# A change to a kernel

A Trainium2 kernel in raw Bass. Each change is traced through the code before it is run; then its result is given, and at the end why.

## The inputs

From the reference program:

~~~python
D_MODEL = 2048
BATCH = 1
SEQ = 256
DEPTH = 1
DEC_BATCH = 8
DEC_SEQ = 1
PAST_LEN = 1024
PAGE_SIZE = 128
EPS = 1e-6
NEG_INF = -1e30
F32 = jnp.float32
POOL_WINDOWS = (2, 4, 8, 16)
POOL_GROUP = D_MODEL // 8
POOL_WIDTH = POOL_GROUP * len(POOL_WINDOWS)
POOL_HIST = max(POOL_WINDOWS) - 1
DIL_CONFIGS = ((128, 1), (512, 4), (2048, 16))
N_DIL = len(DIL_CONFIGS)
DIL_HEAD_DIM = 128
DIL_HEADS = D_MODEL // 256
DIL_WIDTH = DIL_HEADS * DIL_HEAD_DIM
DIL_BLOCK = 128
GLA_HEADS = 4
GLA_KEY_WIDTH = D_MODEL // 2
GLA_VAL_WIDTH = D_MODEL
GLA_DK = GLA_KEY_WIDTH // GLA_HEADS
GLA_DV = GLA_VAL_WIDTH // GLA_HEADS
GLA_RANK = 16
GLA_TAU = 16.0
GLA_CHUNK = 64
N_BRANCH = 3
COL_SIZES = (POOL_WIDTH,) + (DIL_WIDTH,) * (3 * N_DIL) + (GLA_KEY_WIDTH, GLA_KEY_WIDTH, GLA_VAL_WIDTH, GLA_VAL_WIDTH, GLA_RANK, N_BRANCH * D_MODEL)
N_IN = sum(COL_SIZES)
REL_BUCKETS = 32
REL_MAX_DIST = 2048
N_REL_HEADS = N_DIL * DIL_HEADS
MEM_LEN = 256
X_HEADS = 4
D_FF = 11 * D_MODEL // 4
~~~

The reference program's inputs, by name, type and shape:

~~~text
x_prompt: float32 [1, 256, 2048]
x_sample: float32 [8, 1, 2048]
state_pool: float32 [1, 8, 15, 1024]
cache_dil1_kv: float32 [1, 8, 128, 2, 8, 128]
cache_dil2_kv: float32 [1, 8, 512, 2, 8, 128]
cache_dil3_kv: float32 [1, 8, 1024, 2, 8, 128]
state_gla: float32 [1, 8, 4, 256, 512]
cache_mem_kv: float32 [1, 8, 256, 2, 4, 256]
state_ffn_conv: float32 [1, 8, 2, 11264]
mem_prompt: float32 [1, 256, 2048]
rel_bias: float32 [32, 24]
norm_mix_pre: float32 [1, 2048]
norm_mix_post: float32 [1, 2048]
w_in: float32 [1, 2048, 22544]
pool_w: float32 [1, 4, 256, 256]
pool_scale: float32 [1, 1024]
gla_w_a2: float32 [1, 16, 1024]
gla_b_a: float32 [1, 1024]
gla_norm: float32 [1, 2048]
w_br_pool: float32 [1, 1024, 2048]
w_br_dil: float32 [1, 1024, 2048]
w_br_gla: float32 [1, 2048, 2048]
w_mix_out: float32 [1, 2048, 2048]
norm_x_pre: float32 [1, 2048]
norm_x_post: float32 [1, 2048]
norm_mem: float32 [1, 2048]
w_xq: float32 [1, 2048, 1024]
w_xkv: float32 [1, 2048, 2048]
w_xo: float32 [1, 1024, 2048]
norm_ffn_pre: float32 [1, 2048]
norm_ffn_post: float32 [1, 2048]
w_up: float32 [1, 2048, 11264]
conv_w: float32 [1, 3, 11264]
conv_b: float32 [1, 11264]
w_down: float32 [1, 5632, 2048]
~~~

## The kernel

This version passes the check below. Parts that the changes do not touch are left out, as marked.

~~~python
from contextlib import ExitStack
import numpy as np
import concourse.bass as bass
from concourse import mybir
from concourse.alu_op_type import AluOpType as ALU
F32 = mybir.dt.float32
F32R = mybir.dt.float32r
ACT = mybir.ActivationFunctionType
AX = mybir.AxisListType
ds = bass.ds
P = 128
D = 2048
# ... lines 13 to 51 left out
    def at(self, name, body=0):
        return self.sem, body * self.n + (self.n + self.names.index(name) + 1)
# ... lines 54 to 73 left out
    def before(self, b, i=0):
        return self.evac[b], i * self.outs.count(b) + (self.base[b] + 1)
def build(nc, A):
    with ExitStack() as ctx:
# ... lines 78 to 85 left out
        def at(name, shape, off, dt=F32):
            return nc.alloc_sbuf_tensor_at(name, shape, dtype=dt, offset=off, align_bytes=8)
        TB = T * 4
        W_RAW, W_HI, W_LO = (region(RING * SLOT * 4) for _ in range(3))
        R_HH, R_HL = (region(KB * TB) for _ in range(2))
        R_YH, R_YL = (region(FH * TB) for _ in range(2))
        R_M = region(KB * TB)
        R_X = region(KB * TB)
        R_CONST = region(512 * 2 + 2048)
# ... lines 95 to 105 left out
        ident = at("identity", [P, P], R_CONST)
# ... lines 107 to 223 left out
        bank = [ctx.enter_context(nc.psum_tensor(f"bank{b}", [P, 512], F32)) for b in range(8)]
# ... lines 225 to 282 left out
        G_SET = steps("gpsimd_setup", "ident0 ident ones neg stat keep1 keep apart rows0")
# ... lines 284 to 295 left out
        A_GT = steps("scalar_gla_tail", " ".join(f"sd{b}_{t}" for b in range(NS) for t in range(2))
                     + " om0 om1 om2 om3 os sq root yh0 yh1 yh2 yh3")
        V_GT = steps("vector_gla_tail", "qm " + " ".join(f"sn{b}_{t}" for b in range(NS) for t in range(2))
# ... lines 299 to 311 left out
        V_PO = steps("vector_pool", "pos cinv " + " ".join(
            (f"l{g - 1} ua{g - 1} ub{g - 1} " if g else "") + " ".join(f"w{g}_{k}" for k in range(g + 1))
# ... lines 314 to 364 left out
        def x_names(names):
            return " ".join(f"{n}_{h}" for slot in X_SLOTS for w, h in slot for n in names.get(w, "").split())
# ... lines 367 to 374 left out
        xc_in = [[sem(f"mem_cache_{n}_{half}_loaded") for half in ("first", "second")] for n in "abc"]
# ... lines 376 to 393 left out
        P_Y = steps("tensor_y", "c0 c1 c2 c3 c4 " + " ".join(f"y{c}" for c in range(4)))
        A_Y = steps("scalar_y", " ".join(f"y{c} z{c}" for c in range(4)))
        V_Y = steps("vector_y", "c0 c1 c2 c3 c4 " + " ".join(f"y{c}" for c in range(4)))
# ... lines 397 to 468 left out
        def turn(out, in_, rows):
            return nc.tensor.transpose(out, in_, ident[0:rows, 0:rows])
# ... lines 471 to 490 left out
        def _(sp):
# ... lines 492 to 619 left out
            for c in range(4):
                sp.wait_ge(*V_Y.at(f"y{c}"))
# ... lines 622 to 628 left out
        def _(pool):
            for s, n in credits:
                pool.sem_inc(s, n)
            nc.gpsimd.memset(ident[:, :], 0.0).then_inc(G_SET("ident0"), 1)
            pool.wait_ge(*G_SET.at("ident0"))
            nc.gpsimd.affine_select(out=ident[:, :], in_=ident[:, :], compare_op=ALU.not_equal, fill=1.0, base=0,
                                    pattern=[[-1, P]], channel_multiplier=1).then_inc(G_SET("ident"), 1)
# ... lines 636 to 771 left out
            for kind, h, user in (("v", 2, 1), ("k", 3, 2)):
                for half in range(2):
                    pool.wait_ge(*V_X.at(f"k{4 * half + 3}_{user}"))
# ... lines 775 to 787 left out
            pool.wait_ge(*V_Y.at("c4"))
# ... lines 789 to 793 left out
        def _(act):
# ... lines 795 to 907 left out
            def gla_tail(k, h):
                if k < 5:
                    for b in TAIL_SEQS[k]:
                        act.wait_ge(ss_in[b // 2 % 3], state_count(b // 2, h))
                        for t in range(2):
                            st = pair_state(b)[:, t, :]
                            nc.scalar.activation(st, st, ACT.Copy, scale=la[:, ds(h * 2 + t, 1), NP + b])\
                                .then_inc(A_GT(f"sd{b}_{t}"), 1)
# ... lines 916 to 1171 left out
            def x_piece(w, h):
# ... lines 1173 to 1175 left out
                if w == "sc":
# ... lines 1177 to 1179 left out
                    for m in range(2):
                        nc.scalar.activation(xp[:, m, :], bank[XP_BANKS[h]][:, m * NP:(m + 1) * NP], ACT.Exp, scale=1.0 / 16,
                                             bias=xst[:, 2 + m:3 + m], accum_out=xst[:, 4 + m:5 + m])\
                            .then_inc(A_X(f"e{m}_{h}"), 1)
# ... lines 1184 to 1202 left out
                if w == "po":
# ... lines 1204 to 1206 left out
                    for c in range(4):
                        rows = slice(32 * c, 32 * c + NS)
                        copy(xom[rows, :], bank[3][rows, 0:NP]).then_inc(A_X(f"om{c}_{h}"), 1)
# ... lines 1210 to 1255 left out
                        .then_inc(A_N[1](f"hi{t}"), 1)
                if c:
                    squares(c - 1)
            squares(7)
            act.wait_ge(*V_N[1].at("var2"))
            nc.scalar.activation(rstd[:, :], rstd[:, :], ACT.Sqrt).then_inc(A_N[1]("root2"), 1)
            for half, (up, up_e, down, down_e) in enumerate(PH_FFN):
                def conv(p, S, V, j, i, n, hi_first=False):
                    kind, q = j % 2, j // 2
                    col = half * FH + kind * FT
                    if hi_first:
                        split_hi(act, p, j, i)
                    if kind:
                        act.wait_ge(*V.at(f"u{j - 1}", i))
                        g = cg[:, q, :]
                        nc.scalar.activation(g, g, ACT.Gelu_apprx_tanh).then_inc(S(f"g{q}"), 1)
                    if V is V_F[half]:
                        before = V.at(f"lo{q}", i - 1)
                    else:
                        before = V_F[half].at("lo0", 6)
                    act.wait_ge(*before)
                    act.wait_ge(*p.saved(j, i))
                    c = (cg, cv)[kind][:, q, :]
                    nc.scalar.activation(c, sqr[:, j % 3, :], ACT.Identity, scale=param(PC_CW + 176 + col, n),
                                         bias=param(PC_CB + col, n)).then_inc(S(f"c{j}"), 1)
                    copy(unew[:, ds(n + col, 1), :], sqr[:, j % 3:j % 3 + 1, NP - 2:T]).then_inc(S(f"n{j}"), 1)
                    if kind:
                        act.wait_ge(*V.at(f"m{q}", i))
                        copy(y_hi[:, ds(n, 1), :], cv[:, q:q + 1, :]).then_inc(S(f"hi{q}"), 1)
                    if not hi_first:
                        split_hi(act, p, j, i)
                for j in range(6):
                    conv(up, A_F[half], V_F[half], j, 0, j // 2, half == 0 and j < 2)
                with act.Fori(1, 7) as i:
                    for j in range(6):
                        conv(up, A_F[half], V_F[half], j, i, i * 3 + j // 2)
                for j in range(2):
                    conv(up_e, A_FE[half], V_FE[half], j, 0, 21)
                def down_tile(p, S, k, i, n):
                    for r in range(2):
                        act.wait_ge(projected, p.c(2 * k + r, i) + 1)
                        if r and half == 0:
                            copy(merged[:, ds(n, 1), :], bank[p.outs[k]][:, None, 0:T]).then_inc(evac[p.outs[k]], 1)
                        if more(p, 2 * k + r, i):
                            split_hi(act, p, 2 * k + r, i)
                        if r and half == 1:
                            act.wait_ge(*p.saved(k, i))
                            act.wait_ge(*(V_OUT["down"].at(f"acc{k}", i - 1) if S == "down" else V_OUT["down"].at("acc0", 4)))
                            nc.scalar.activation(sqr[:, k:k + 1, :], merged[:, ds(n, 1), :], ACT.Square)\
                                .then_inc(A_OUT[S](f"sq{k}"), 1)
                with act.Fori(0, 4) as i:
                    for k in range(3):
                        down_tile(down, "down", k, i, i * 3 + k)
                for k in range(3):
                    down_tile(down, "down", k, 4, 12 + k)
                down_tile(down_e, "down_end", 0, 0, 15)
            norm(2, None)
            for c in range(4):
                act.wait_ge(*P_Y.at(f"y{c}"))
                copy(ytok[:, 0, c * 512:c * 512 + 512], bank[(3, 6)[c % 2]][:, :]).then_inc(A_Y(f"y{c}"), 1)
                copy(ytok_s[:, c * 512:c * 512 + 512], bank[(5, 0)[c % 2]][0:NS, :]).then_inc(A_Y(f"z{c}"), 1)
        @block.tensor
        def _(pe):
            pe.wait_ge(*G_SET.at("ident"))
            pe.wait_ge(par_loaded, 14 * 16)
            for g, (rows, c0) in enumerate([(P, 0), (104, P), (88, 232), (88, 320), (88, 408)]):
                mm = turn(bank[7][:, c0:c0 + rows], prow[0:rows, g, :], rows)
            mm.then_inc(P_SET("par"), 1)
            pe.wait_ge(bias_loaded, 32)
            pe.wait_ge(*G_SET.at("neg"))
            for g in range(3):
                nc.tensor.matmul(bank[3 + g][0:8, 0:383], relx[:, 8 * g:8 * g + 8], onehot[:, 383 * g:383 * g + 383],
                                 start=True, stop=True).then_inc(P_SET(f"tz{g}"), 1)
            off = 3 * 383
            at0 = 0
            for g in range(3):
                nc.tensor.matmul(bank[6][0:8, at0:at0 + DSLOTS[g]], relx[:, 8 * g:8 * g + 8],
                                 onehot[:, off + at0:off + at0 + DSLOTS[g]], start=True, stop=True)
                at0 += DSLOTS[g]
            for g in range(3):
# ... lines 1336 to 1341 stand in the diff
                return product(pe, PH_GA, 0, 0, 0, [H_BLOCKS[n]], first=n == 0, fresh=n == 0, last=n == KB - 1)
            for t in range(KB):
                if t == 0:
                    pe.wait_ge(*A_SET.at("sx2"))
                    pe.wait_ge(*V_SET.at("sx1"))
                if t < 4:
                    pe.wait_ge(*V_SET.at(("tz0", "tz1", "tz2", "sb")[t]))
                else:
                    pe.wait_ge(*V_SET.at(f"lo{t - 5}" if t > 4 else "par"))
                out = bank[3 + t % 5]
                turn(out[:, 0:P], xtok[:, 0, t * P:t * P + P], P)
                turn(out[:, P:NP], xtok[:, 1, t * P:t * P + P], P)
                turn(out[:, NP:T], xtok_s[:, t * P:t * P + P], NS).then_inc(P_SET(f"x{t}"), 1)
                if t >= 5:
                    gate_block(t - 5)
            for n in range(KB - 5, KB):
                mm = gate_block(n)
            mm.then_inc(projected, 1)
            def gla_head(h, tail):
                p = PH_GLA
                for j in range(12):
                    product(pe, p, j, j, h, H_BLOCKS).then_inc(projected, 1)
                    tail(j)
                    if j == 4:
                        pe.wait_ge(*V_GLA.at("ke1_1", h))
                        for m in range(2):
                            for t in range(2):
                                mm = turn(bank[3][:, m * NP + t * P:m * NP + t * P + P], g_kh[:, t, m * P:m * P + P], P)
                        mm.then_inc(P_GLA("t_kh"), 1)
                    if j == 5:
                        pe.wait_ge(*p.saved(3, h))
                        pe.wait_ge(*A_GLA.at("o0", h - 1))
                        for m in range(2):
                            for t in range(2):
                                nc.tensor.matmul(bank[4][:, m * P:m * P + P], g_kt[:, t, m * P:m * P + P],
                                                 g_qt[:, t, m * P:m * P + P], start=t == 0, stop=t == 1)
                        for m in range(2):
                            for t in range(2):
                                c = m * P + 64
                                mm = nc.tensor.matmul(bank[4][0:64, c:c + 64], g_kx[:, t, m, :],
                                                      g_qt[:, t, c:c + 64], start=t == 0, stop=t == 1)
                        mm.then_inc(P_GLA("a"), 1)
                    if j == 8:
                        pe.wait_ge(*p.saved(7, h))
                        pe.wait_ge(*V_GLA.at("S1_1", h - 1))
                        for m in range(2):
                            for v in range(4):
                                mm = turn(bank[6 + m][:, v * P:v * P + P], g_vT[:, v, m * P:m * P + P], P)
                            mm.then_inc(P_GLA(f"t_v{m}"), 1)
                        pe.wait_ge(*V_GT.at("var", h - 1))
                        for v in range(4):
                            mm = turn(bank[5][0:NS, v * P:v * P + P], g_vT[:, v, NP:T], P)
                        mm.then_inc(P_GLA("t_vs"), 1)
                    def intra(m, name):
                        for v in range(4):
                            mm = nc.tensor.matmul(bank[4 + m][:, v * P:v * P + P], g_vtok[:, m, v * P:v * P + P],
                                                  g_at[:, m, :], start=v == 0, stop=False, skip_group_check=True)
                        mm.then_inc(P_GLA(name), 1)
                    def inter(name):
                        for v in range(4):
                            for t in range(2):
                                mm = nc.tensor.matmul(bank[5][:, v * P:v * P + P], g_S[:, t, v * P:v * P + P],
                                                      g_qt[:, t, P:NP], start=False, stop=v == 3 and t == 1,
                                                      skip_group_check=True)
                        mm.then_inc(P_GLA(name), 1)
                    def update(m, name):
                        for t in range(2):
                            mm = nc.tensor.matmul(bank[6 + t][:, :], g_khtok[:, m, t * P:t * P + P], g_vtok[:, m, :],
                                                  start=True, stop=True)
                        mm.then_inc(P_GLA(name), 1)
                    if j == 9:
                        pe.wait_ge(*V_GLA.at("vtok1", h))
                        pe.wait_ge(*G_GLA.at("mask", h))
                        intra(0, "o0a")
                        update(0, "u0")
                    if j == 10:
                        pe.wait_ge(*A_GLA.at("vs", h))
                        intra(1, "o1a")
                        pe.wait_ge(*V_GLA.at("S0_1", h))
                        inter("i1")
# ... lines 1422 to 1500 left out
            def dil_tail(k, h, last=False):
# ... lines 1502 to 1527 left out
                if k == 6:
                    pe.wait_ge(*V_DT.at("sn", h))
                    for g in range(3):
                        n = DSLOTS[g]
                        mm = nc.tensor.matmul(bank[7][0:n, NS * g:NS * g + NS], ssamp[:, g * P:g * P + n],
                                              ident[0:NS, 0:NS], start=True, stop=True)
# ... lines 1534 to 1665 left out
            def spread(h, n):
# ... lines 1667 to 1671 left out
                mm.then_inc(P_X(f"sp{n}_{h}"), 1)
            def x_piece(w, h):
# ... lines 1674 to 1702 left out
                if w in ("ka", "kb"):
                    for n in ((0, 1) if w == "ka" else (2, 3)):
                        if n < 2:
                            pe.wait_ge(*V_X.at(f"ql_{h}"))
                            if h:
                                pe.wait_ge(*V_X.at(f"k{2 * n + 5}_{h - 1}"))
                        else:
                            pe.wait_ge(*V_X.at(f"k{2 * (n - 2) + 1}_{h}"))
                        spread(h, n)
                if w == "sm":
                    pe.wait_ge(*V_X.at(("ql_0", "ql_2", "ql_2", "ql_3")[h]))
                    pe.wait_ge(*V_X.at(f"k7_{h}"))
                    if h:
                        pe.wait_ge(*A_X.at(("qt_2", "ps_1", "pt_2")[h - 1]))
                    for mt in range(2):
                        mm = turn(bank[7][0:NS, mt * P:mt * P + P], xsct[:, mt, :], P)
                    mm.then_inc(P_X(f"sct_{h}"), 1)
                if w == "ps":
                    pe.wait_ge(*V_X.at(f"sn_{h}"))
                    for mt in range(2):
                        mm = nc.tensor.matmul(bank[7][:, 256 + mt * NS:264 + mt * NS], ssx[:, mt * P:mt * P + P],
                                              ident[0:NS, 0:NS], start=True, stop=True)
                    mm.then_inc(P_X(f"ps_{h}"), 1)
                if w == "po":
                    pe.wait_ge(*A_X.at(f"ps_{h}"))
                    pe.wait_ge(*(A_X.at(("pt_1", "xo_1", "pt_3")[h - 1]) if h else V_XT.at("x12")))
                    for half in range(2):
                        pe.wait_ge(*x_loaded_cache("v", h, half))
                    for b in range(NS):
                        for mt in range(2):
                            r = 32 * (2 * (b % 2) + mt)
                            mm = nc.tensor.matmul(bank[3][r:r + NS, 0:NP], xps[:, mt, b, :], x_buffer("v", h)[:, b, mt, :],
                                                  start=b < 2, stop=b >= NS - 2)
                    mm.then_inc(P_X(f"po_{h}"), 1)
                if w == "pv":
                    pe.wait_ge(*A_X.at(f"om3_{h}"))
                    if h == 0:
                        pe.wait_ge(*V_X.at("sel"))
                    for t in range(2):
                        mm = nc.tensor.matmul(bank[3][:, 272 + t * NS:280 + t * NS], xom[:, t * P:t * P + P], xsel[:, :],
                                              start=True, stop=True)
                    mm.then_inc(P_X(f"pv_{h}"), 1)
                if w == "oo":
                    pe.wait_ge(*V_KV.at(f"t{9 + 2 * h}"))
                    pe.wait_ge(*A_X.at(f"pt_{h}"))
                    pe.wait_ge(*V_X.at(("k7_3", "k7_3", "ol_0", "ol_1")[h]))
                    for t in range(2):
                        for mt in range(2):
                            e0 = h * NP + t * P
                            mm = nc.tensor.matmul(bank[O_BANKS[h]][:, t * NP:(t + 1) * NP], kvtok2[:, mt, e0:e0 + P],
                                                  xpT[h][:, mt, :], start=mt == 0, stop=mt == 1)
                    mm.then_inc(P_X(f"o_{h}"), 1)
            def xo_part(p, j, r, i, k0, n, **how):
                return product(pe, p, j, 2 * j + r, i, over(o_hi, o_lo, n, r * P + k0 * 2 * P, k0, 2 * P), fresh=r == 0,
                               first=k0 == 0, last=k0 + n == 8, **how)
            for u, work in enumerate(X_SLOTS):
                if u < 8:
                    product(pe, PH_XQ, u, u, 0, H_BLOCKS, each=None if u else lambda n: V_N[0].at(f"lo{n}"))\
                        .then_inc(projected, 1)
                    if u < KA:
                        kv_turn(u)
                elif u - 8 < KB - KA:
                    product(pe, PH_KB, u - 8, u - 8, 0, MEM_BLOCKS, cols=NP).then_inc(projected, 1)
                    if u > 8:
                        kv_turn(u - 9 + KA)
                elif u - 8 == KB - KA:
                    kv_turn(KB - 1)
                for w, h in work:
                    x_piece(w, h)
                if u == X_EARLY:
                    for j, r in ((0, 0), (0, 1), (1, 0)):
                        xo_part(PH_XO, j, r, 0, 0, 6, each=lambda n: V_X.at(f"ols_{n // 2}"))
            def xo_slot(p, j, i):
                for r in range(2):
                    mm = xo_part(p, j, r, i, 0, 8)
                mm.then_inc(projected, 1)
            pe.wait_ge(*V_X.at("ols_3"))
            for r in range(2):
                mm = xo_part(PH_XO, 0, r, 0, 6, 2)
            mm.then_inc(projected, 1)
            xo_part(PH_XO, 1, 0, 0, 6, 2)
            xo_part(PH_XO, 1, 1, 0, 0, 8).then_inc(projected, 1)
            xo_slot(PH_XO, 2, 0)
            with pe.Fori(1, 2) as i:
                for j in range(3):
                    xo_slot(PH_XO, j, i)
            xo_slot(PH_XO_E, 0, 0)
            pe.wait_ge(hr_in, 16)
            for c in range(4):
                for r in range(4):
# ... lines 1793 to 1798 stand in the diff
                pe.wait_ge(*A_N[1].at(f"q{t}"))
                nc.tensor.matmul(bank[7][r:r + 32, 0:T], ones[:, 0:32], square(t), start=t < 4, stop=t >= KB - 4)\
                    .then_inc(P_N[1](f"s{t}"), 1)
            def up_block(j, n):
                return product(pe, PH_FFN[0][0], j, j, 0, [H_BLOCKS[n]], fresh=n == 0, first=n == 0, last=n == KB - 1)
            LAG = 10
            pe.wait_ge(*V_N[1].at("var"))
            for n in range(KB):
                pe.wait_ge(*V_N[1].at(f"lo{n}"))
                for j in range(2):
                    mm = up_block(j, n)
                    if n == KB - 1:
                        mm.then_inc(projected, 1)
                if n >= 5:
                    square_sum(n - 5)
                if n >= LAG:
                    up_block(2, n - LAG)
            for t in range(KB - 5, KB):
                square_sum(t)
            for n in range(KB - LAG, KB):
                if n == KB - LAG + 2:
                    pe.wait_ge(*V_N[1].at("four"))
                    nc.tensor.matmul(bank[7][:, 0:T], ones[:, :], acc[:, :], start=True, stop=True).then_inc(P_N[1]("all"), 1)
                mm = up_block(2, n)
            mm.then_inc(projected, 1)
            for half, (up, up_e, down, down_e) in enumerate(PH_FFN):
                for j in range(0 if half else 3, 6):
                    product(pe, up, j, j, 0, H_BLOCKS).then_inc(projected, 1)
                with pe.Fori(1, 7) as i:
                    for j in range(6):
                        product(pe, up, j, j, i, H_BLOCKS).then_inc(projected, 1)
                for j in range(2):
                    product(pe, up_e, j, j, 0, H_BLOCKS).then_inc(projected, 1)
                def down_slot(p, k, r, i):
                    product(pe, p, 2 * k + r, k, i, over(y_hi, y_lo, FH // 2, 0, r * FH // 2), first=r == 0,
                            last=r == 1).then_inc(projected, 1)
                pe.wait_ge(*V_F[half].at("lo2", 6))
                for k in range(3):
                    for r in range(2):
                        if k == 0 and r == 1:
                            pe.wait_ge(*V_FE[half].at("lo0"))
                        down_slot(down, k, r, 0)
                with pe.Fori(1, 5) as i:
                    for k in range(3):
                        for r in range(2):
                            down_slot(down, k, r, i)
                if half == 1:
                    for c in range(5):
                        for r in range(2):
                            mm = turn(bank[3 + c][0:2 * FT, r * P:r * P + P], unew[:, :, 2 * c + r], P)
# ... lines 1849 to 1855 stand in the diff
                if c >= 2:
                    pe.wait_ge(*A_Y.at(f"z{c - 2}"))
                    pe.wait_ge(*V_Y.at(f"y{c - 2}"))
                else:
                    pe.wait_ge(*V_Y.at("c4"))
                    pe.wait_ge(*V_N[2].at("var"))
                for t in range(4):
                    for m in range(2):
                        turn(bank[(a, b)[m]][:, t * P:t * P + P], xres[:, 4 * c + t, m * P:m * P + P], P)
                    mm = turn(bank[z][0:NS, t * P:t * P + P], xres[:, 4 * c + t, NP:T], P)
                mm.then_inc(P_Y(f"y{c}"), 1)
        @block.vector
        def _(dve):
            dve.wait_ge(x_loaded, 48)
            dve.wait_ge(*G_SET.at("stat"))
            nc.vector.tensor_tensor_reduce(out=junk[1][:, :], in0=xtok[:, 1, :], in1=xtok[:, 1, :], scale=1.0, scalar=0.0,
                                           op0=ALU.mult, op1=ALU.add, accum_out=stat[:, 1:2]).then_inc(V_SET("sq1"), 1)
            dve.wait_ge(*V_SET.at("sq1"))
            dve.wait_ge(*A_SET.at("sq2"))
            nc.vector.tensor_scalar(stat[:, 3:6], stat[:, 0:3], 1.0 / D, EPS, ALU.mult, ALU.add).then_inc(V_SET("var"), 1)
            dve.wait_ge(*A_SET.at("root"))
            nc.vector.reciprocal(stat[:, 9:12], stat[:, 6:9]).then_inc(V_SET("rstd"), 1)
            dve.wait_ge(*V_SET.at("rstd"))
            nc.vector.tensor_scalar(xtok[:, 1, :], xtok[:, 1, :], stat[:, 10:11], None, ALU.mult).then_inc(V_SET("sx1"), 1)
            dve.wait_ge(*P_SET.at("par"))
            nc.vector.tensor_copy(par[:, 0:PC_END], bank[7][:, 0:PC_END]).then_inc(V_SET("par"), 1)
            for g in range(3):
                dve.wait_ge(*P_SET.at(f"tz{g}"))
                nc.vector.tensor_copy(toep[:, g, 0:383], bank[3 + g][0:8, 0:383]).then_inc(V_SET(f"tz{g}"), 1)
            dve.wait_ge(*P_SET.at("sb"))
            nc.vector.tensor_copy(sbias_all[:, 0:SSEEN + 3], bank[6][0:8, 0:SSEEN + 3]).then_inc(V_SET("sb"), 1)
            def first_lo(c):
                for n, half in enumerate(HALVES):
                    dve.wait_ge(hi_ready, 2 * c + 1 + n)
                    nc.vector.tensor_tensor(w_lo[:, c, half], raw[:, c, half], w_hi[:, c, half].bitcast(F32),
                                            ALU.subtract).then_inc(lo_ready, 1)
            for t in range(KB):
                dve.wait_ge(*A_SET.at(f"hi{t}"))
                nc.vector.scalar_tensor_tensor(out=h_lo[:, t, :], in0=bank[3 + t % 5][:, 0:T],
                                               scalar=param(PC_MIXPRE, t), in1=h_hi[:, t, :].bitcast(F32),
                                               op0=ALU.mult, op1=ALU.subtract).then_inc(V_SET(f"lo{t}"), 1)
                if t in (0, 9):
                    first_lo(t // 9)
            first_lo(2)
            dve.wait_ge(*G_SET.at("ident"))
            nc.vector.tensor_reduce(g_sel[:, :], ident[:, :].rearrange("p (c r) -> p r c", r=32)[:, 0:NS, :], AX.X, ALU.add)\
                .then_inc(V_SET("sel"), 1)
            split_lo(dve, PH_GA, 0)
            for t in range(8):
                dve.wait_ge(*P_PRE.at(f"z{t}"))
                nc.vector.tensor_scalar(la[:, t, :], bank[3 + t % 4][:, 0:T], param(PC_BA, t), None, ALU.add)\
                    .then_inc(V_PRE(f"z{t}"), 1)
            def log_decay(n):
                z = la[:, DEC[n], :]
                dve.wait_ge(*A_PRE.at(f"ln{n}"))
                nc.vector.scalar_tensor_tensor(out=z, in0=z, scalar=0.0, in1=gtmp[:, DEC[n], :],
                                               op0=ALU.min, op1=ALU.subtract).then_inc(V_PRE(f"min{n}"), 1)
                dve.wait_ge(*V_PRE.at(f"min{n}"))
                nc.vector.tensor_scalar(z, z, 1.0 / 16, None, ALU.mult).then_inc(V_PRE(f"scale{n}"), 1)
                dve.wait_ge(*V_PRE.at(f"scale{n}"))
                for t in range(DEC[n].start, DEC[n].stop):
                    nc.vector.tensor_tensor_scan(la[:, t, 0:NP], scan_keep[:, :], la[:, t, 0:NP], 0.0,
                                                 ALU.mult, ALU.add).then_inc(V_PRE(f"scan{t}"), 1)
            def later_heads(j):
                if j == 6:
                    log_decay(1)
            dve.wait_ge(*G_SET.at("keep"))
            log_decay(0)
            def gla_head(h, tail):
                p = PH_GLA
                for j in range(12):
                    ps = bank[p.outs[j]]
                    dve.wait_ge(projected, p.c(j, h) + 1)
                    if j == 0:
                        dve.wait_ge(*A_GLA.at("dec", h))
                    if j < 2:
                        nc.vector.tensor_scalar(g_qs[:, ds(h * 2 + j, 1), :], ps[:, None, NP:T], 1.0 / 16, None,
                                                ALU.mult).then_inc(V_GLA(f"qs{j}"), 1)
                        nc.vector.scalar_tensor_tensor(out=g_qt[:, j, :], in0=ps[:, 0:NP], scalar=1.0 / 16,
                                                       in1=g_qt[:, j, :], op0=ALU.mult, op1=ALU.mult)\
                            .then_inc(evac[p.outs[j]], 1)
                    elif j < 4:
# ... lines 1938 to 1945 left out
                        for m in range(2):
                            nc.vector.tensor_scalar(kh_in_chunks[:, m, 0, :], g_kx[:, t, m, :],
                                                    g_dec[:, t, 2 * m + 1:2 * m + 2], None, ALU.mult)\
                                .then_inc(V_GLA(f"ke{t}_{m}"), 1)
# ... lines 1950 to 1983 left out
            def gla_tail(k, h):
# ... lines 1985 to 1989 left out
                if k < 5:
                    for b in TAIL_SEQS[k]:
                        dve.wait_ge(vb_in[b // 2 % 2], h * 32 + (b // 4 * 16 + 16))
                        dve.wait_ge(*A_GT.at(f"sd{b}_1", h))
                        for t in range(2):
                            st = pair_state(b)[:, t, :]
                            nc.vector.scalar_tensor_tensor(out=st, in0=g_vb[:, b % 4, :],
                                                           scalar=g_ks[:, ds(h * 2 + t, 1), b], in1=st,
                                                           op0=ALU.mult, op1=ALU.add).then_inc(V_GT(f"sn{b}_{t}"), 1)
# ... lines 1999 to 2084 left out
            def dil_tail(k, h):
# ... lines 2086 to 2107 left out
                if k == 5:
# ... lines 2109 to 2127 left out
                    for g in range(3):
                        nc.vector.tensor_scalar(pdiag[:, g, :], ident[0:NS, 0:NS], ssamp[:, SSEEN + g:SSEEN + g + 1],
# ... lines 2130 to 2137 left out
            nc.vector.tensor_reduce(dsel[:, :], ident[:, :].rearrange("p (c r) -> p r c", r=32)[:, 0:NS, :], AX.X, ALU.add)\
# ... lines 2139 to 2209 left out
            for j in range(8):
# ... lines 2211 to 2220 left out
                for k in range(g + 1):
                    if k:
                        dve.wait_ge(*V_PO.at(f"w{g}_{k - 1}"))
                    first, by = (2 << k) - 1, 1 << k
                    nc.vector.tensor_tensor(wsum[k % 2][:, :, first:UW], src[:, :, first:UW],
                                            src[:, :, first - by:UW - by], ALU.add).then_inc(V_PO(f"w{g}_{k}"), 1)
                    src = wsum[k % 2]
                dve.wait_ge(*V_PO.at(f"w{g}_{g}"))
# ... lines 2229 to 2289 left out
            def y_rows(c):
                dve.wait_ge(*P_Y.at(f"y{c}"))
                nc.vector.tensor_copy(ytok[:, 1, c * 512:c * 512 + 512], bank[(4, 7)[c % 2]][:, :]).then_inc(V_Y(f"y{c}"), 1)
# ... lines 2293 to 2342 left out
            nc.vector.tensor_reduce(xsel[:, :], ident[:, :].rearrange("p (c r) -> p r c", r=32)[:, 0:NS, :], AX.X, ALU.add)\
                .then_inc(V_X("sel"), 1)
            nc.vector.tensor_copy(xhot[:, :], ident[0:NS, 0:NS]).then_inc(V_X("hot"), 1)
# ... lines 2346 to 2351 left out
            def x_piece(w, h):
# ... lines 2353 to 2356 left out
                if w == "sc":
# ... lines 2358 to 2365 left out
                    for m in range(2):
                        nc.vector.tensor_scalar(xp[:, m, :], xp[:, m, :], xst[:, 6 + m:7 + m], None, ALU.mult)\
                            .then_inc(V_X(f"n{m}_{h}"), 1)
# ... lines 2369 to 2374 left out
                if w in ("ka", "kb"):
                    for n in ((0, 1) if w == "ka" else (2, 3)):
                        dve.wait_ge(*P_X.at(f"sp{n}_{h}"))
                        for k in range(2):
# ... lines 2379 to 2383 left out
                            ins.then_inc(V_X(f"k{b}_{h}"), 1)
# ... lines 2385 to 2466 left out
            for half, (up, up_e, down, down_e) in enumerate(PH_FFN):
# ... lines 2468 to 2528 left out
                if half == 1:
                    for c in range(5):
                        dve.wait_ge(*P_Y.at(f"c{c}"))
                        nc.vector.tensor_copy(newtok[:, 2 * c:2 * c + 2, :],
                                              bank[3 + c][0:2 * FT, 0:NP].rearrange("p (r e) -> p r e", e=P))\
                            .then_inc(V_Y(f"c{c}"), 1)
# ... lines 2535 to 2564 left out
def kernel(**inputs):
# ... lines 2566 to 2577 left out
    return tuple(r.results[0][f"out_{name}"] for name, _ in _OUTS)
~~~

## The check

Each version is built for the chip and then run in the instruction-level simulator with its race detector on. The run must end, and the outputs must be finite and agree with the reference within bounds. A version can fail by a data race, a semaphore race, a deadlock, NaN or inf, wrong values, a read of memory that it has not written, or a refusal by the build. The simulator fills memory that was never written with NaN and refuses most reads of bytes that still belong to an earlier tile.

## Change 1, to the kernel above

~~~diff
--- before.py
+++ after.py
@@ -1336,6 +1336,9 @@
                 mm = nc.tensor.matmul(bank[6][0:8, SSEEN + g:SSEEN + g + 1], relx[:, 8 * g:8 * g + 8],
                                       onehot[:, off + SSEEN + g:off + SSEEN + g + 1], start=True, stop=True)
             mm.then_inc(P_SET("sb"), 1)
+            def keep_busy(n, b=7):
+                for _ in range(n):
+                    nc.tensor.matmul(bank[b][:, 0:P], ident[:, :], ident[:, :], start=True, stop=True)
             H_BLOCKS = over(h_hi, h_lo)
             def gate_block(n):
                 pe.wait_ge(*V_SET.at(f"lo{n}"))
@@ -1793,6 +1796,7 @@
                     mm = turn(bank[3 + c][:, r * 2 * FT:(r + 1) * 2 * FT], hrows[:, 4 * c + r, :], 2 * FT)
                 mm.then_inc(P_H(f"h{c}"), 1)
             xo_slot(PH_XO_E, 1, 0)
+            keep_busy(7)
             norm(1, V_OUT["xo_end"].at("acc3"))
             def square_sum(t):
                 r = 32 * (t % 4)
@@ -1849,7 +1853,10 @@
                         mm.then_inc(P_Y(f"c{c}"), 1)
                 for r in range(2):
                     down_slot(down_e, 0, r, 0)
+            keep_busy(6)
             norm(2, V_OUT["down_end"].at("acc0"))
+            pe.wait_ge(*V_Y.at("c4"))
+            keep_busy(25, 3)
             for c in range(4):
                 pe.wait_ge(*V_N[2].at(f"x{4 * c + 3}"))
                 a, b, z = ((3, 4, 5), (6, 7, 0))[c % 2]
~~~

### Trace

1. The hunks, in order.
 - Hunk 1 defines `keep_busy(n, b=7)`: n matmuls into `bank[b][:, 0:P]`, both operands `ident`, `start=True, stop=True`, with no semaphore increment.
 - Hunk 2 calls `keep_busy(7)` after `xo_slot(PH_XO_E, 1, 0)` and before `norm(1, ...)`: bank 7, columns 0 to 127, all partitions.
 - Hunk 3 calls `keep_busy(6)` on bank 7 before `norm(2, ...)`, then adds `pe.wait_ge(*V_Y.at("c4"))` and `keep_busy(25, 3)` on bank 3 before the final y loop.

2. Operand legality. `ident` is `at("identity", [P, P], R_CONST)`, F32 by the default dtype; the output is [128,128] fp32, 512 bytes within one 2 KiB bank. `turn` and the `ssamp` matmul already give `ident` to the tensor engine. The stationary and moving operands are the same SBUF bytes, both only read. This is legal.

3. Is `ident` still intact late in the kernel? It is allocated at a fixed offset in `R_CONST`. The final loop's `turn(..., P)` reads `ident[0:128, 0:128]` after both later calls, and the `unew` and `hrows` transposes read it too. The producer wait `pe.wait_ge(*G_SET.at("ident"))` opens the tensor program. No printed line rewrites it.

4. Scope of the name. `keep_busy` is defined in the tensor function's body before any use, at the indentation of `H_BLOCKS`. Its `b` is a parameter and its loop variable is `_`, so no outer name is captured.

5. Hunk 2: who last used bank 7 before the call? Of the cross-attention pieces printed, `sct_h` (columns 0:256) and `ps_h` (256 onward) write bank 7. Their readers are on other engines. For head 3, `po` waits `A_X.at("ps_3")`, `oo` waits `A_X.at("pt_3")`, and the sums are finished before `ols_3`. The read of `sct_3` precedes `sn_3`, on which `ps` waits. So those readers are closed on the tensor queue.

6. Could a later product have put a result in bank 7? PH_XO and the `hrows` turns are the candidates. The turns write `bank[3 + c]` for c in 0 to 3, so banks 3 to 6. The output banks of PH_XO are in left-out lines. After the norm, `square_sum` writes `bank[7][r:r + 32, 0:T]` with `start=t < 4`, its first write waiting on `A_N[1].at("q0")`. The norm's own arguments name `V_OUT["xo_end"].at("acc3")`, and bank 7 is used for norm sums, which suggests that projections avoid it. FFN's up phase is open in parallel with bank 7 sums, and turn banks 3 to 7 at "c" likewise, so projections use banks 0 to 2.

7. Does the filler disturb `has_written` for norm 1? Each filler matmul has `start=True`, which clears bank 7's bits over all four quadrants and sets columns 0 to 127. Then `square_sum(0..3)` starts each quadrant afresh with `start=True`, clearing again. No partial sum is open in bank 7 at the call, since step 5's groups all have `stop` and have been read.

8. Hunk 3, `keep_busy(6)` on bank 7. Immediately before, in half 1, `turn(bank[3 + c][0:2 * FT, ...], unew...)` with c = 4 writes `bank[7][0:2*FT, 0:256]` and increments `P_Y("c4")`. The vector engine then does `dve.wait_ge(*P_Y.at("c4"))` and `tensor_copy(newtok[:, 8:10, :], bank[7][0:2 * FT, 0:NP]...)`, incrementing `V_Y("c4")`. Between the c4 turn and `keep_busy(6)` the tensor engine runs only `down_slot(down_e, 0, r, 0)` for r = 0, 1. Does a wait in there cover `V_Y("c4")`?

9. `product` waits for weight slots and, through `evac`, for its output bank to be free. Evacuation of `down` outputs by the vector engine might come after the c copies in vector order. The position of that block is lines 2528 to 2534: `if half == 1: for c in range(5)`, followed by left-out lines that may include the last down tile. `down_e` slot r = 0 needs its bank, freed by a `down` tile evacuation; with three projection banks that tile is several slots earlier, evacuated before the copies in the vector program.

10. The author's own code shows the ordering need. The following `pe.wait_ge(*V_Y.at("c4"))` is placed after `norm(2, ...)`, and the original y loop waits `V_Y.at("c4")` before writing bank 3. However, `norm(2, ...)` itself writes a sum bank; if it is bank 7, as in norm 1, the passing code must have ordered that write after the copy. Its argument `V_OUT["down_end"].at("acc0")` is a vector step that follows the c4 copy if the residual add comes after it. That wait stands inside `norm`, after `keep_busy(6)`. It therefore protects the norm and not the filler.

11. What if the copy is late? The filler overwrites `bank[7][0:2*FT, 0:128]` with the identity, while vector still reads columns 0:256. That is an unordered tensor write against a vector read of one bank and quadrant, which the Trainium skill's PSUM page names as a collision to be guarded by semaphore.

12. `keep_busy(25, 3)` on bank 3: `V_Y("c4")` follows c0's copy in vector order, so the bank 3 reader is closed. The norm's bank is not 3 by the y loop's prior waits on `V_N[2].at("var")` only if it is elsewhere; bank 7 fits norm 1. No added wait forms a cycle that the printed lines show: the `c4` copy's own wait is for `P_Y("c4")`, whose turn stands earlier on the tensor queue.

13. Forecast: the first fault expected is the bank 7 filler before `norm(2)`, unordered with vector's c4 read of bank 7. An unseen wait inside `product` is the remaining way it could be closed.

Verdict before the run: it fails with a data race (chance of passing: 30 in 100).

### Result

The version failed with a data race.

~~~text
PsumBankConflict: PSUM bank conflict (core 0): PE WRITE(bank7) and the earlier DVE READ(bank7) both use PSUM bank 7, partitions 0-31, and nothing orders them: the earlier instruction is DVE instruction #2411 and engine PE is only synchronized with DVE instructions through #2404.
Prior Instruction I-22610 : DVE TensorCopy wait:S[tensor_y]>=14 out=[dt.float32@conv_new_rows_197_set+1024:[[1280, 88], [1, 256]]] in=[dt.float32@bank7_set:[[512, 88], [1, 256]]]  update:S[vector_y]++1
Current Instruction I-18316 :  PE Matmult out=[dt.float32@bank7_set:[[512, 128], [1, 128]]] in=[dt.float32@identity_58_set:[[128, 128], [1, 128]], dt.float32@identity_58_set:[[128, 128], [1, 128]]] start_tensor_calc=True stop_tensor_calc=True tile_size=(128, 128) tile_position=(0, 0) 
~~~

## Trying a fix

Steps 8 to 11 found it: the PE write of 128 columns of bank 7 is `keep_busy(6)`, and DVE #2411 is the c4 copy into `newtok`. Waits on PE reach only #2404. The added `c4` wait must stand before this call; there it also covers bank 3.

~~~diff
--- before.py
+++ after.py
@@ -1854,7 +1854,7 @@
                 for r in range(2):
                     down_slot(down_e, 0, r, 0)
+            pe.wait_ge(*V_Y.at("c4"))
             keep_busy(6)
             norm(2, V_OUT["down_end"].at("acc0"))
-            pe.wait_ge(*V_Y.at("c4"))
             keep_busy(25, 3)
             for c in range(4):
~~~

The c4 copy finishes before the first filler, and its only printed wait is for a turn issued earlier on the tensor queue, so no cycle appears. Both `down_e` slots are already issued too. The wait still precedes the bank 3 filler. No semaphore count changes. What remains is a hidden fault at bank 3, if the left-out body of `norm` used it, though bank 7 is likelier. Chance of passing: 90 in 100.

The patched version passed the check.

The run confirms that the patched version passes the check; it was not run on a chip. The patch cures the fault by ordering the c4 copy before the first `keep_busy(6)` write. It gives up only the chance for those fillers to start before that copy ends. All filler calls remain. The forecast's "bank 7 is likelier" for `norm` guesses at left-out lines. `keep_busy(7)` was not tested alone.

## Why change 1 failed

The rule comes from the message and from the Trainium skill's PSUM page: two engines on one bank and quadrant need a semaphore between them. Before the change, the y loop's own wait for `c4` stood ahead of its first writes to banks 3 and 7.

A run on a chip would be harmed if the two accesses overlapped in time (not run): `PSUM_COLLISION` with wrong reads; a late copy would also read identity values from columns 0 to 127 of bank 7.

The trace in hindsight. The trace's forecast was right. Steps 8 and 11 decided it. The message settles the doubt of steps 8, 9 and 13 about a wait inside `product`: none there covers the copy. Step 9's range "lines 2528 to 2534" is false: 2528 is left out, and the printed block runs from 2529 to 2534. Steps 6, 9, 10 and 12 rested on left-out lines, for the projection banks, the vector order around the copies and the bank of `norm(2, ...)`. Step 5 also guessed, since the lines that read `sct` are left out. Step 4's last clause is false as written: `keep_busy` takes `nc`, `bank`, `ident` and `P` from outside; what holds is that its own `b` and `_` rebind no outer name. The patched version keeps both other filler calls, and the check found no fault in them there.

To carry over. When matmuls, fillers included, are added on a PSUM bank, find the earlier reads and writes by other engines in the bank and quadrants that they write, and check that a wait covering those accesses stands before the added matmuls, not merely before the next real use.
